# A change to a kernel

A Trainium2 kernel in raw Bass. Each change is traced through the code before it is run; then its result is given, and at the end why.

## The inputs

From the reference program:

~~~python
D_MODEL = 1024
BATCH = 1
SEQ = 256
DEPTH = 2
HEAD_DIM = 64
N_SB = 6
N_DSA = 6
N_IDX = 8
IDX_DIM = 64
TOPK_MAX = 256
N_HG = 4
HG_DK = 128
HG_DV = 64
D_FF = 4 * D_MODEL
ROPE_THETA = 500000.0
ROT_DIM = HEAD_DIM // 4
Q_BLOCK = 128
HG_CHUNK = 64
EPS = 1e-6
F_MIN = 1e-12
NEG = -1e30
W_SB = N_SB * HEAD_DIM
W_DSA = N_DSA * HEAD_DIM
W_HF = N_HG * HG_DK
W_HV = N_HG * HG_DV
IDX_SCALE = (IDX_DIM * N_IDX) ** -0.5
SPLITS = (W_SB, W_SB, W_SB,
          W_DSA, HEAD_DIM, HEAD_DIM,
          N_IDX * IDX_DIM, IDX_DIM, N_IDX,
          W_HF, W_HF, W_HV, W_HV,
          D_MODEL, D_MODEL, D_MODEL)
D_IN = sum(SPLITS)
DEPTH_2 = 1
MEM_LEN = 256
GRID_W = 64
NA_HEADS = D_MODEL // (2 * HEAD_DIM)
NA_WIN_ROWS = 8
NA_WIN_COLS = 16
DIL_PAIRS = ((128, 1), (512, 4), (2048, 16))
DIL_GROUPS = len(DIL_PAIRS)
DIL_HEADS_PER_GROUP = D_MODEL // (4 * HEAD_DIM)
DIL_HEADS = DIL_GROUPS * DIL_HEADS_PER_GROUP
DIL_BLOCK = 128
MEM_HEADS = 4
T5_BUCKETS = 32
T5_MAX_DIST = 1024
def setup_inputs(seed=0):
    out = dict(first_inputs(seed))
    for name, value in second_inputs(seed + 1).items():
        if name != "x":
            out[name + "_2"] = value
    return out
def setup_inputs(seed=0):
    import zlib
    import numpy as np
    out = dict(_drawn_inputs(seed))
    spreads = {}
    factors = {'norm_mix': 3.234,
     'qn_dsa': 5.829,
     'kn_dsa': 6.961,
     'hgrn_lb': 3.562,
     'hgrn_onorm': 4.469,
     'g_mix_2': 8.0,
     'qk_gain_2': 4.251,
     't5_table_2': 4.041,
     'g_mem_2': 8.0,
     'b_r1_2': 64.0,
     'b_r2_2': 34.768,
     'na_rpb_2': 4.558,
     'g_ffn_2': 8.0}
    for name, (base, spread) in spreads.items():
        noise = np.random.default_rng([zlib.crc32(name.encode()), seed]).standard_normal(out[name].shape)
        drawn = base * np.exp(spread * noise) if base else spread * noise
        out[name] = jnp.asarray(drawn.astype(out[name].dtype))
    for name, factor in factors.items():
        out[name] = (out[name] * factor).astype(out[name].dtype)
    return out
~~~

## The kernel

This version passes the check below. Parts that the changes do not touch are left out, as marked.

~~~python
import math
from contextlib import ExitStack
import numpy as np
import concourse.bass as bass
from concourse import mybir
F32 = mybir.dt.float32
U32 = mybir.dt.uint32
ALU = mybir.AluOpType
ACT = mybir.ActivationFunctionType
AX = mybir.AxisListType
P = 128
T = 256
NT = T // P
D = 1024
KD = D // P
DEPTH = 2
HD = 64
# ... lines 18 to 20 left out
N_SB, N_DSA, N_IDX, N_HG, HG_DV, HG_CHUNK = 6, 6, 8, 4, 64, 64
# ... lines 22 to 33 left out
D_FF = 4 * D
# ... lines 35 to 45 left out
MSLOTS = 12
# ... lines 47 to 53 left out
PT_NEEDS = (5, 5, 6, 6, 2, 2, 2, 3, 3, 3, 4, 1)
DIL_UNITS, NA_UNITS = 4, 12
PT_GAIN = (0, 0, 1, 1, 2, 2, 2, 3, 3, 3, 4, 5)
# ... lines 57 to 63 stand in the diff
    c = [(n, "w_mem_kv_2", 0, 0, w) if n == "kv" else (n, "w_in", 0, COL[{"d": "dq", "si": "sv"}.get(n, n)], w)
         for n, w, _ in projections(l)]
    c += [(("g", j), "w_in", 0, COL["gsb"] + 512 * j, 512) for j in range(6)]
# ... lines 67 to 78 left out
        for kind, v in (("dl", u), ("dn", u - 1), ("dt", u - 2), ("dp", u - 3)):
# ... lines 80 to 83 left out
GATE_ORDER = ("m1", "m2", "m5", "m6", "m7", "m3", "m4")
def block2_steps():
# ... lines 86 to 107 left out
    for u in range(6, 19):
        four = unit(u)
# ... lines 110 to 125 left out
ROW_PLACE = {"m1": ("ty0", 0), "m5": ("ty0", 1), "m2": ("tx0", 0), "m6": ("tx0", 1), "m3": ("tx1", 0), "m7": ("tx1", 1),
             "m4": ("ty1", 0)}
ROW_STARTS = {"m1": "ty0", "m2": "tx0", "m7": "tx1", "m4": "ty1"}
ROW_ENDS = {"m5": "ty0", "m6": "tx0", "m3": "tx1", "m4": "ty1"}
WO_ORDER = (("m1", "m5", "m2", "m6", "m7", "m3", "m4"), GATE_ORDER)
# ... lines 131 to 137 stand in the diff
    def g(n=1):
# ... lines 139 to 152 stand in the diff
    att = attn_steps(N_DSA // 2 * NT)
    at = 0
    for j in range(LEVELS):
        n = 3 if j < 4 else 2
        s.append(("lm", j))
# ... lines 158 to 171 left out
class Banks:
# ... lines 173 to 177 left out
    def give(self, key, long=False, told=True):
        if long:
            b = RING + self.long_turn % 2
            self.long_turn += 1
        else:
            b = self.turn % self.ring
            self.turn += 1
        self.give_at(key, b, told)
    def give_at(self, key, b, told=True):
        assert key not in self.at, key
# ... lines 188 to 193 left out
        b, _, f = self.at[key]
        return self.full_sem[b], f + 1
    def freed(self, key):
        b, u, _ = self.at[key]
        return self.free_sem[b], u + 1
    def before(self, key):
        b, u, _ = self.at[key]
        return self.free_sem[b], u
def build(nc, a, out):
    ctx = ExitStack()
    with ctx:
# ... lines 205 to 207 left out
        def sem(name):
            return ctx.enter_context(nc.semaphore(name))
        CW = a["c_main"].shape[1]
# ... lines 211 to 214 left out
        hT = sb("hT", [P, KD, T])
        small = sb("small", [P, 512])
        REGION = 27712
        region = sb("region", [P, REGION + CW])
        cst = region[:, REGION:REGION + CW]
        class Cutter:
            def __init__(self, tile, end, at=0):
                self.tile, self.end, self.at = tile, end, at
            def cut(self, *dims):
                n = math.prod(dims)
                v = self.tile[:, self.at:self.at + n]
                self.at += n
                assert self.at <= self.end, self.at
                if len(dims) == 2:
                    v = v.rearrange("p (a b) -> p a b", a=dims[0])
                elif len(dims) == 3:
                    v = v.rearrange("p (a b c) -> p a b c", a=dims[0], b=dims[1])
                return v
# ... lines 233 to 271 left out
        A = Cutter(region, REGION)
        sqT, skT, sv = A.cut(3, T), A.cut(3, T), A.cut(NT, 384)
# ... lines 274 to 284 left out
        hqT = A.cut(N_HG, T)
        at_f = A.at
        fT = A.cut(N_HG, T)
# ... lines 288 to 292 left out
        sbL = A.cut(N_SB, 384)
# ... lines 294 to 301 left out
        at_hsg = A.at
        hsg = [Cutter(region, REGION, at_hsg + 256 * j).cut(T) for j in range(2)]
        A.at += 768
        gT = A.cut(24, T)
# ... lines 306 to 316 left out
        M = Cutter(region, REGION)
        hid = M.cut(NF, T)
        at_corners = M.at
        corners = [M.cut(8, P) for _ in range(2)]
# ... lines 321 to 342 left out
        own_flat = own_slot[:, :, :].rearrange("p k n -> p (k n)")
# ... lines 344 to 349 left out
        def prb2(u):
            if u % 3 == 0:
                return (own_flat if u < DIL_UNITS else hT_flat)[:, 0:1536]
            return xn2_flat[:, 0:1536] if u % 3 == 1 else PP[:, 0, 1536:3072]
        own_quarters = own_flat.rearrange("p (j k n) -> p j k n", j=4, k=4)
        low_quarters = Cutter(region, REGION).cut(2, 4, 256)
# ... lines 356 to 363 stand in the diff
        p_corners = Cutter(region, slot_at(7), slot_at(6) + 2048).cut(8, 256)
        def oT2(c):
# ... lines 366 to 381 left out
        eight = fine[3][:, :, 0:8]
# ... lines 383 to 406 left out
        bank_full = [sem(f"bank{b}_full") for b in range(8)]
        bank_free = [sem(f"bank{b}_free") for b in range(8)]
        slot_full = [sem(f"slot{j}_full") for j in range(MSLOTS)]
        (x_late_loaded, first_half_loaded, down_chunk_used, consts_loaded, x_loaded, first_loaded, eps_set, act_step, dve_step, ss_ready, ffn_squared, ffn_summed,
         rs_ready, diag_ready, log1p_ready, exp_z_ready, sp_ready, sba_ready, head_sums, head_std, R_ready, sig_ready, f_ready,
         logf_ready, level_exponents, level_exps, level_ready, o_sums, o_std, og_ready, rel_used, rowmax_ready,
         exps_ready, probs_ready, probsT_used, gates_ready, mix_ready, hid_ready, lb_shifted, lb_exps,
         mem_loaded, kv_stored, kv_loaded, dense_turned, dense_hT, t5_loaded, t5_masked, t5_stored, t5_copied, bias_loaded, seg_squared, seg_sums, seg_std, seg_normed,
# ... lines 415 to 421 stand in the diff
             "exps_ready probs_ready probsT_used gates_ready mix_ready hid_ready lb_shifted lb_exps "
             "mem_loaded kv_stored kv_loaded dense_turned dense_hT t5_loaded t5_masked t5_stored t5_copied bias_loaded seg_squared seg_sums seg_std seg_normed "
             "router_shifted router_exps gates_made gateT_ready gate_stored aT_ready sig2_ready "
# ... lines 425 to 431 stand in the diff
        chunk_at = {c[0]: n for n, c in enumerate(chunks)}
        arrive, slot_total = [], [0] * MSLOTS
        for n, c in enumerate(chunks):
            slot_total[n % SLOTS] += 16 * len(COLUMNS.get(c[0][1], ())) or 16 * {"w_br": 3, "w_down": 2}.get(c[2], 1)
            arrive.append((slot_full[n % SLOTS], slot_total[n % SLOTS]))
# ... lines 437 to 441 left out
        def slot(n):
            return ring[:, n % SLOTS, :, :]
        def by_expert(q, g):
            return q > 0 and not (q == QUADS - 1 and g > 0)
        bk = Banks(bank_full, bank_free)
        last_use = [None] * NCH
        def used(chunk, key):
            last_use[chunk_at[chunk]] = bk.full(key)
# ... lines 450 to 457 stand in the diff
            bk.give((l, "d", 0))
            give_turns(l, "hT", 1)
            bk.give((l, "d", 1))
            used((l, "d"), (l, "d", 1))
            for n, _, w in projections(l)[1:-4]:
# ... lines 463 to 467 left out
                if n in ("iq", "hi"):
# ... lines 469 to 472 left out
                    for part in (("iq",) if n == "iq" else ("hi", "hg")):
                        used((l, part), (l, "ty1", fam))
                elif n != "hg":
                    for m in range(w):
# ... lines 477 to 495 stand in the diff
                elif s[0] == "z":
                    for h in (2 * s[1], 2 * s[1] + 1):
                        bk.give((l, "z", h))
# ... lines 499 to 672 left out
        N_MIX, N_MEM, N_MLP, N_P, N_FFN = (0, 3), 1, (2, 4), 5, 6
        ACT_TURNS = {n: (0, 1) if n in (N_MIX[1], N_P) else (0, 2) for n in range(N_FFN)}
        def hid_done(l, tile):
            return hid_ready, 16 * l + 2 * (tile // 4 + 1)
        def up_weights(l, c):
# ... lines 678 to 689 stand in the diff
                w = slot(chunk_at[(l, "iq")])
                return [[w[:, 4 * kh:4 * kh + 4, 256 * fh:256 * fh + 256] for kh in range(2)] for fh in range(2)]
            return [[slot(chunk_at[(l, n)])[:, 4 * kh:4 * kh + 4, 0:256] for kh in range(2)] for n in ("hi", "hg")]
        def row_weight_sums(l, c):
            a21 = row_weights(l, c)[1][0]
# ... lines 695 to 700 left out
        def p_weight_sums_at(c):
            a21 = p_weights(c)[1][0]
            three = (own_flat[:, 0:1024], aux_flat[:, 1024:2048], own_flat[:, 3072:4096]) if c == 5 else \
                (PP[:, 0, 0:1024], PP[:, 1, 0:1024], aux_flat[:, 0:1024])
            s1, s2, s4 = [v.rearrange("p (k n) -> p k n", k=4) for v in three]
# ... lines 706 to 713 left out
        def wo_weight_sums(l, n):
            a21 = wo_weights(l, n)[1][0]
# ... lines 716 to 728 left out
        def load_chunk(queue, m):
# ... lines 730 to 732 left out
            if j != HALVES:
                flat = wslot[j].rearrange("p k n -> p (k n)")
                dst = flat.rearrange("p (e f) -> p e f", e=4)
            g, piece = c // 4, c % 4
            if by_expert(q, g):
                rows = a[("w1_2", "w3_2", "w2_2")[g]][0, 4 * q + piece].rearrange("(p k) n -> p (k n)", p=P)
                if j != HALVES:
                    queue.dma_start(flat, rows).then_inc(exp_arrive[m][0], 16)
                    return
                src = rows.rearrange("p (e f) -> p e f", e=4)
            elif g < 2 and q == 0:
                w = a[("w1_2", "w3_2")[g]][0, es].rearrange("e (c k p) n -> p c e k n", p=P, c=4)
                dst = dst.rearrange("p e (k n) -> p e k n", k=2)
                for e in range(4):
                    queue.dma_start(dst[:, e], w[:, piece, e]).then_inc(exp_arrive[m][0], 16)
# ... lines 748 to 766 left out
        def load_expert(queue, q, ex):
            src = a[("w1_2", "w3_2", "w2_2")[q % 3]][0, bass.ds(ex, 1), :, :].rearrange("e (k p) n -> p (e k) n", p=P)
            dst = wslot[q]
            if q % 3 == 2:
                dst = dst.rearrange("p k n -> p (k n)").rearrange("p (k n) -> p k n", k=4)
# ... lines 772 to 886 left out
        def _(pe):
# ... lines 888 to 894 left out
            def arrived(chunk):
                n = chunk_at[chunk]
                pe.wait_ge(*arrive[n])
                return slot(n)
            def wait_freed(keys):
                last = {}
                for k in keys:
                    s, v = bk.freed(k)
                    last[bk.bank(k)] = max(v, last.get(bk.bank(k), 0))
                for b in sorted(last):
                    pe.wait_ge(bank_free[b], last[b])
# ... lines 906 to 919 left out
            def feature_major(key, w, act, halves=(0, 1)):
                b = bank_of(key) if 0 in halves else psum[bk.bank(key)]
                for k in range(4 * halves[0], 4 * halves[-1] + 4):
                    t = mm(b[:, 0:T], w[:, k, :], act[:, k, :], start=(k == 0), stop=(k == KD - 1))
                if 1 in halves:
                    full(t, key)
# ... lines 926 to 998 left out
            def row_products(l, c):
                (a11, a12), (a21, a22) = row_weights(l, c)
                (b11, b12), (b21, b22) = raw_quarters()
                s1, s2, s3, s4 = row_weight_sums(l, c)
                r1, r2, r3, r4 = [gate_rows_sums[0][:, j] for j in range(4)]
                for part in (("iq",) if c == "iq" else ("hi", "hg")):
                    arrived((l, part))
                for n, m in enumerate(GATE_ORDER):
# ... lines 1007 to 1010 left out
                    if 2 <= n < 6:
                        pe.wait_ge(row_quarter_sums, 8 * l + 4 * ROW_SEVENS.index(c) + n - 1)
# ... lines 1013 to 1020 left out
            def p_product(c, m):
                (a11, a12), (a21, a22) = p_weights(c)
                (b11, b12), (b21, b22) = h_quarters()
                s1, s2, s3, s4 = p_weight_sums_at(c)
                r1, r2, r3, r4 = [p_row_sums_at[:, j] for j in range(4)]
# ... lines 1026 to 1032 left out
                if 2 <= n < 6:
                    pe.wait_ge(p_quarter_sums, 4 * P_SEVENS.index(c) + n - 1)
# ... lines 1035 to 1042 left out
            def wo_product(l, n, m):
                (a11, a12), (a21, a22) = wo_weights(l, n)
                (b11, b12), (b21, b22) = mix_quarters()
                s1, s2, s3, s4 = wo_weight_sums(l, n)
                r1, r2, r3, r4 = [wo_row_sums_at[:, j] for j in range(4)]
# ... lines 1048 to 1062 left out
                if m in ROW_ENDS:
                    full(t, (l, ROW_ENDS[m], "wo", n))
            def gate_product(l, c, t2, m):
# ... lines 1066 to 1083 stand in the diff
                b = psum[bk.bank((l, {"ux": "gx", "uy": "gy"}[name], c, t2))][:, P * place:P * place + P]
                for k in range(4):
                    t = mm(b, left[:, k, P * t2:P * t2 + P], right[:, k, :], start=(k == 0), stop=(k == 3))
# ... lines 1087 to 1089 left out
            for l in range(DEPTH):
# ... lines 1091 to 1115 left out
                for s in MIX:
# ... lines 1117 to 1123 left out
                    elif kind == "rt":
                        pe.wait_ge(R_ready, l + 1)
                        b, c = bank_of(key), s[1]
                        for i in range(NT):
# ... lines 1128 to 1138 stand in the diff
                            for g in range(DIL_G):
                                b = bank_of((2, "t5", g))
                                t = mm(b[0:4, :], t5_tab[:, 4 * g:4 * g + 4], t5_onehot[:, 512 * g:512 * g + 512],
# ... lines 1142 to 1149 stand in the diff
                        for hh, r in enumerate(rows):
                            t = mm(b[hh][:, T:T + P], skT[r, c, P:T], sqT[r, c, P:T], start=False, stop=True)
# ... lines 1152 to 1175 left out
                    elif kind == "ix":
                        i, j = s[1], s[2]
                        if i == 0 and j == 0:
                            wait_freed([(l, "rt", c) for c in range(9)])
# ... lines 1180 to 1189 left out
                    elif kind == "hl" and s[1] < LAST:
                        j = s[1]
                        half = HG_CHUNK >> (j - 1)
# ... lines 1193 to 1210 left out
                    elif kind == "ho":
                        pe.wait_ge(rows_copied, 2 * l + 2)
                        wait_freed([(l, "hj"), (l, "hx"), (l, "hl", LAST, 0), (l, "hl", LAST, 1)])
# ... lines 1214 to 1554 left out
        def _(act):
            A_ = nc.scalar.activation
            steps = [0]
            def link(ins):
                ins.then_inc(act_step, 1)
                steps[0] += 1
                act.wait_ge(act_step, steps[0])
            def read(key):
                act.wait_ge(*bk.full(key))
                return psum[bk.bank(key)]
            def free(ins, key):
                ins.then_inc(bank_free[bk.bank(key)], 1)
# ... lines 1567 to 1584 left out
            def seg_square(j):
# ... lines 1586 to 1599 left out
                dst = (squares if j else mem_squares)[:, 0:NT * w].rearrange("p (i f) -> p i f", i=NT)
                A_(dst, src, ACT.Square).then_inc(seg_squared, 1)
            def seg_sqrt(j):
                nh = segments[j][2]
                act.wait_ge(seg_sums, j + 1)
                A_(seg_sd[:, :, 0:nh], seg_ss[:, :, 0:nh], ACT.Sqrt, bias=eps_c, scale=1.0 / HD).then_inc(seg_std, 1)
            def attention(at, kind, u):
                segs, i, _ = at.duos[u]
                U, w = at.first + u, P * at.tiles(u) * len(at.duos[u][0])
                if kind == "dl":
                    if len(at.parts(u)) > 1:
                        act.wait_ge(rowmax_ready, at.in_parts(u))
                    for hh in range(2):
                        if len(at.parts(u)) == 1:
                            act.wait_ge(*bk.freed((at.tag, "dl", u, 0, hh)))
# ... lines 1615 to 1629 left out
            def row_m1(l, c):
                A_(row_corners[:, 6, :], read((l, "ty0", c))[:, 0:256], ACT.Copy).then_inc(row_m1_copied, 1)
                act.wait_ge(*bk.freed((l, "ty1", c)))
                return row_corners[:, 0:4, :].rearrange("p (f i) n -> p f i n", f=2)
            act.wait_ge(eps_set, 1)
            for l in range(DEPTH):
# ... lines 1636 to 1644 left out
                A_(sd14, ss14, ACT.Sqrt, bias=eps_c, scale=1.0 / HD).then_inc(head_std, 1)
                four = row_m1(l, "iq")
# ... lines 1647 to 1655 left out
                four = row_m1(l, "hh")
# ... lines 1657 to 1659 left out
                for i in range(NT):
                    A_(hsg[i], four[:, 1, i, :], ACT.Sigmoid, scale=r_[i]).then_inc(sig_ready, 1)
# ... lines 1662 to 1671 left out
                for s in MIX:
                    kind, key = s[0], (l,) + s
                    if kind == "g":
                        if l == 0 and s[1] == 0:
# ... lines 1676 to 1686 stand in the diff
                    elif kind == "gs":
                        n = 24 - LATE_GATES
# ... lines 1689 to 1705 stand in the diff
                        free(A_(RT[:, s[1], :], read(key)[:, 0:T], ACT.Copy), key)
                    elif kind == "z":
                        for h in (2 * s[1], 2 * s[1] + 1):
                            t = A_(sbL[:, h, :], read((l, "z", h))[:, 0:384], ACT.Abs)
                        link(t)
                        two = sbL[:, 2 * s[1]:2 * s[1] + 2, :]
                        A_(two, two, ACT.Exp, scale=-1.0).then_inc(exp_z_ready, 1)
                    elif kind == "ln":
# ... lines 1714 to 1718 left out
                        A_(fT, fT, ACT.Ln).then_inc(logf_ready, 1)
                    elif kind == "u":
                        two = sbL[:, 2 * s[1]:2 * s[1] + 2, :]
                        for h in (2 * s[1], 2 * s[1] + 1):
                            act.wait_ge(*bk.freed((l, "u", h)))
# ... lines 1724 to 1744 left out
                    elif kind == "on":
                        act.wait_ge(o_sums, l + 1)
                        A_(sd8, ss8, ACT.Sqrt, bias=eps_c, scale=1.0 / HD).then_inc(o_std, 1)
# ... lines 1748 to 1751 left out
                for n in range(2):
                    if n:
                        act.wait_ge(wo_added, 2 * l + 1)
                    A_(row_corners[:, 6, :], read((l, "ty0", "wo", n))[:, 0:256], ACT.Copy).then_inc(wo_m1_copied, 1)
                norm(N_MLP[l])
                tiles = hid.rearrange("p (c f t) n -> p c t f n", f=2, t=2)
                for n in range(16):
                    c, t2 = n // 2, n % 2
                    A_(corners[t2][:, 6, :], read((l, "uy", c, t2))[:, 0:P], ACT.Copy).then_inc(m1_copied, 1)
                    act.wait_ge(*bk.freed((l, "uy", c, t2)))
                    four = corners[t2][:, 0:4, :]
                    link(A_(four, four, ACT.Relu))
                    A_(tiles[:, c, t2], four.rearrange("p (f i) t -> p f (i t)", f=2), ACT.Square).then_inc(hid_ready, 1)
# ... lines 1765 to 1771 left out
            for st in B2:
                if st[0] == "p" and st[3] == 1 and P_ORDER.index(st[1]) % 2 == 0:
                    projected(st[1], st[2])
                elif st[0] == "pk":
# ... lines 1776 to 1778 left out
                    four = p_corners[:, 0:4, :].rearrange("p (f i) n -> p f i n", f=2)
# ... lines 1780 to 1846 left out
        def _(dve):
            V = nc.vector
            steps = [0]
            def link(ins):
                ins.then_inc(dve_step, 1)
                steps[0] += 1
                dve.wait_ge(dve_step, steps[0])
            def read(key):
                dve.wait_ge(*bk.full(key))
                return psum[bk.bank(key)]
            def free(ins, key):
                ins.then_inc(bank_free[bk.bank(key)], 1)
            def own(key):
                dve.wait_ge(*bk.freed(key))
            def bc(ap, dims):
                return ap.broadcast_to([P] + dims)
# ... lines 1863 to 2032 left out
            def p_row_quarter_sums():
# ... lines 2034 to 2036 left out
                r1, r2, r3, r4 = [p_row_sums_at[:, j] for j in range(4)]
# ... lines 2038 to 2041 left out
            def p_weight_sums(c):
                dve.wait_ge(*arrive[chunk_at[(2, ("p", c))]])
                (a11, a12), (a21, a22) = p_weights(c)
                s1, s2, s3, s4 = p_weight_sums_at(c)
# ... lines 2046 to 2051 left out
                V.tensor_tensor(s4, a12, s2, ALU.subtract).then_inc(p_quarter_sums, 1)
            def p_corner_sums(c):
# ... lines 2054 to 2057 left out
                eight = p_corners.rearrange("p (a b) n -> p a b n", a=2)
                pairs = p_corners.rearrange("p (a b) n -> p a b n", b=2)
# ... lines 2060 to 2068 left out
            def wo_sums(l, m):
                (b11, b12), (b21, b22) = mix_quarters()
                r1, r2, r3, r4 = [wo_row_sums_at[:, j] for j in range(4)]
                if m in (1, 2, 4, 5):
                    if m == 1:
                        dve.wait_ge(*arrive[chunk_at[(l, ("wo", 0))]])
                    (a11, a12), (a21, a22) = wo_weights(l, 0)
                    s1, s2, s3, s4 = wo_weight_sums(l, 0)
# ... lines 2077 to 2083 left out
                elif m == 3:
                    dve.wait_ge(mix_ready, KD * l + 4)
                    V.tensor_tensor(r1, b12, b11, ALU.subtract).then_inc(wo_row_sums, 1)
                elif m == 7:
                    dve.wait_ge(mix_ready, KD * l + 8)
                    dve.wait_ge(wo_row_sums, 4 * l + 1)
                    V.tensor_tensor(r2, b22, r1, ALU.subtract).then_inc(wo_row_sums, 1)
                    V.tensor_tensor(r3, b22, b12, ALU.subtract).then_inc(wo_row_sums, 1)
                    dve.wait_ge(wo_row_sums, 4 * l + 2)
                    V.tensor_tensor(r4, r2, b21, ALU.subtract).then_inc(wo_row_sums, 1)
            def second_wo_sums(l):
                dve.wait_ge(*arrive[chunk_at[(l, ("wo", 1))]])
                (a11, a12), (a21, a22) = wo_weights(l, 1)
                s1, s2, s3, s4 = wo_weight_sums(l, 1)
                V.tensor_tensor(s1, a21, a22, ALU.add).then_inc(wo_quarter_sums, 1)
                dve.wait_ge(wo_quarter_sums, 8 * l + 5)
                V.tensor_tensor(s2, s1, a11, ALU.subtract).then_inc(wo_quarter_sums, 1)
                V.tensor_tensor(s3, a11, a21, ALU.subtract).then_inc(wo_quarter_sums, 1)
                dve.wait_ge(wo_quarter_sums, 8 * l + 6)
                V.tensor_tensor(s4, a12, s2, ALU.subtract).then_inc(wo_quarter_sums, 1)
            def wo_corner_sums(l, n):
                dve.wait_ge(wo_m1_copied, 2 * l + n + 1)
                eight = row_corners.rearrange("p (a b) n -> p a b n", a=2)
                pairs = row_corners.rearrange("p (a b) n -> p a b n", b=2)
# ... lines 2108 to 2118 left out
                four = row_corners[:, 0:4, :].rearrange("p (f i) n -> p f i n", f=2)
                for i in range(NT):
# ... lines 2121 to 2137 stand in the diff
                link(V.tensor_tensor(r1, b12, b11, ALU.subtract))
                link(V.tensor_tensor(r2, b22, r1, ALU.subtract))
# ... lines 2140 to 2160 stand in the diff
                dve.wait_ge(*hid_done(l, 17 + 2 * c4))
                if c4 >= 2:
                    dve.wait_ge(down_chunk_used, 7 * l + c4 - 1)
                (a11, a12), (a21, a22) = down_rows(c4)
# ... lines 2165 to 2175 left out
                V.tensor_tensor(asum[:, 4], a12, a22, ALU.subtract).then_inc(sums_ready, 1)
# ... lines 2177 to 2189 left out
            for l in range(DEPTH):
# ... lines 2191 to 2196 left out
                for i in range(NT):
                    dve.wait_ge(*bk.freed((l, "d", i)))
# ... lines 2199 to 2226 left out
                for k in (0, 4):
                    t = V.tensor_tensor(hT[:, k:k + 4, :], hR[:, k:k + 4, :], bc(rsb, [4, T]), ALU.mult)
                free(t, (l, "rsb"))
                own((l, "rsb"))
                gate_weight_sums(l, "hf")
# ... lines 2232 to 2241 stand in the diff
                    seg_norm(0)
                for s in MIX:
# ... lines 2244 to 2252 stand in the diff
                            free(V.tensor_tensor(t5_rows[:, cs], read(key)[0:4, :], t5_rows[:, cs], ALU.add), key)
                            own(key)
                            V.tensor_copy(t5_rows[:, cs], t5_rows[:, cs]).then_inc(t5_masked, 1)
                    elif kind == "ln":
                        for c in range(3):
# ... lines 2258 to 2265 left out
                            V.tensor_tensor(two, two, bc(sbmask.unsqueeze(1), [2, 384]), ALU.mult).then_inc(sp_ready, 1)
# ... lines 2267 to 2269 left out
                    elif kind == "hp":
                        for m in range(N_HG):
                            if m < 2:
                                dve.wait_ge(seven_sigmoids, 6 * l + m + 1)
# ... lines 2274 to 2277 left out
                        V.tensor_scalar(fT, fT, F_MIN, None, ALU.max).then_inc(f_ready, 1)
# ... lines 2279 to 2286 left out
                    elif kind == "ix":
                        i, j = s[1], s[2]
                        n = l * 16 + 8 * i + j
                        dve.wait_ge(*bk.freed(key))
# ... lines 2291 to 2310 left out
                    elif kind == "lv":
                        j, e = s[1], E[s[1] % 2]
                        if j < 2:
                            dve.wait_ge(*bk.full((l, "rt", 8)))
                        elif j == 2:
                            dve.wait_ge(*bk.full((l, "hx")))
                        else:
                            dve.wait_ge(*bk.full((l, "hl", j - 2, 0)))
# ... lines 2319 to 2331 left out
                        else:
                            half = HG_CHUNK >> (j - 1)
# ... lines 2334 to 2343 left out
                    elif kind == "lm":
                        j, e = s[1], E[s[1] % 2]
                        dve.wait_ge(level_exps, l * LEVELS + j + 1)
                        if j == LAST:
                            V.tensor_tensor(KF[:, :, 0, :], fT[:, :, 0:P], kT[:, :, 0:P], ALU.mult)
                            V.tensor_tensor(KF[:, :, 1, ::-1], fT[:, :, P:T], kT[:, :, P:T], ALU.mult)
                            V.tensor_tensor(e, e, hqT, ALU.mult).then_inc(level_ready, 1)
                            continue
                        half = P if j == 0 else HG_CHUNK >> (j - 1)
# ... lines 2353 to 2363 left out
                    elif kind == "hl":
                        j, hp = s[1], s[2]
# ... lines 2366 to 2373 left out
                        half = HG_CHUNK >> (j - 1)
                        src = read(key)[:, :].rearrange("p (h i m c) -> p h i m c", h=N_HG, i=NT, c=half)
                        for i in range(NT):
                            dst = attT[:, :, i, :].rearrange("p h (m s c) -> p h m s c", s=2, c=half)[:, :, :, 1, :]
                            msk = hgmask[:, j - 1, i, :].rearrange("p (m c) -> p m c", c=half).unsqueeze(1)
                            t = V.copy_predicated(dst, bc(msk, [N_HG, HG_CHUNK // half, half]).bitcast(U32), src[:, :, i])
                        free(t, key)
# ... lines 2381 to 2387 stand in the diff
                        dve.wait_ge(*bk.freed(key))
                        link(V.tensor_tensor(og2, og, og, ALU.mult))
# ... lines 2390 to 2400 left out
                for m in range(KD):
                    y = ymul[m % 2]
                    if m % 4 == 0:
                        dve.wait_ge(seven_sigmoids, 6 * l + 4 + m // 2)
# ... lines 2405 to 2694 left out
~~~

## The check

Each version is built for the chip and then run in the instruction-level simulator with its race detector on. The run must end, and the outputs must be finite and agree with the reference within bounds. A version can fail by a data race, a semaphore race, a deadlock, NaN or inf, wrong values, a read of memory that it has not written, or a refusal by the build. The simulator fills memory that was never written with NaN and refuses most reads of bytes that still belong to an earlier tile. The race detector takes semaphore waits and drains, with what follows from them, as order. Queue order serves between TensorE's matmuls and transposes, except in the row-tile case below; on another engine it does not order a compute instruction's write after an earlier compute instruction's read, whatever the distance. It also counts as data races, when nothing orders them, two engines on one PSUM bank and 32-partition quadrant, reads included; two matmuls from different row tiles of one tiling mode into one bank and quadrant; and two Pool instructions in which different Q7 cores both read or both write the same 16 partitions, the cores being counted from each operand's start partition. A wait on an engine's compute instruction covers its earlier compute instructions. Most reads of SBUF or PSUM bytes last written under another tensor's name are refused, padding included.

## Change 1, to the kernel above

~~~diff
--- before.py
+++ after.py
@@ -57,7 +57,6 @@
 PROJ = (("d", 512, 2), ("iq", 512, 2), ("kv", 512, 2), ("hi", 256, 2), ("hg", 256, 2), ("si", 456, 2),
         ("hf", 512, 4), ("hq", 512, 4), ("sk", 384, 3), ("sq", 384, 3))
 COLUMNS = {"d": (("dq", 448), ("ik", 64)), "si": (("sv", 384), ("dv", 64), ("iw", 8))}
-FM = {n: (n, w - 1) for n, _, w in PROJ[-4:]}
 def projections(l):
     return [p for p in PROJ if l == 0 or p[0] != "kv"]
 def chunks_of_layer(l):
@@ -131,7 +130,12 @@
 TURNS_AT = "m7"
 LEVELS = 7
 LAST = LEVELS - 1
-SEVENS = ("hf", 4, 5)
+SEVENS = ("hf", "hq", "skq", 4, 5)
+SEVEN_TILES = {"hf": 2, "hq": 2, "skq": 3, 4: 2, 5: 2}
+SIGMOIDS = ("hf", 4, 5)
+def seven_no(c, t2):
+    return sum(SEVEN_TILES[b] for b in SEVENS[:SEVENS.index(c)]) + t2
+SEVEN_UNITS = seven_no(SEVENS[-1], SEVEN_TILES[SEVENS[-1]])
 GATE_STARTS, GATE_ENDS = {"m1": "gy", "m2": "gx"}, {"m3": "gx", "m4": "gy"}
 def mixer_steps():
     gates = iter([("g", m) for m in range(24 - LATE_GATES)])
@@ -139,14 +143,18 @@
         return [next(gates) for _ in range(n)]
     def gm(c, t2, *products):
         return [("gm", c, t2, m) for m in products]
+    def whole(c, t2):
+        return gm(c, t2, *GATE_ORDER)
+    def corners(c, t2):
+        return [("gc", c, t2), ("gf", c, t2)]
     s = []
-    s += gm("hf", 0, *GATE_ORDER) + [("gc", "hf", 0), ("gf", "hf", 0)]
-    s += gm("hf", 1, *GATE_ORDER) + [("gc", "hf", 1), ("gf", "hf", 1), ("hq", 0)]
-    s += [("rt", c) for c in range(9)] + [("hj",)] + [("hq", m) for m in range(1, 4)]
-    s.append(("hp",))
+    s += whole("hf", 0) + corners("hf", 0) + [("gw", "skq", 0)] + whole("hf", 1)
+    s += [("rt", c) for c in range(9)] + [("hj",)] + corners("hf", 1) + [("gw", "skq", 1)]
+    s += whole("hq", 0) + corners("hq", 0) + whole("hq", 1) + corners("hq", 1) + [("hp",)]
     half = N_IDX // 2
-    s += [("ix", 0, j) for j in range(half)] + [("sk", 0)] + [("ix", 0, j) for j in range(half, N_IDX)] + [("tk", 0)]
-    s += [("sk", m) for m in (1, 2)] + [("sq", m) for m in range(3)] + [("t5",)]
+    s += whole("skq", 0) + [("ix", 0, j) for j in range(half)] + corners("skq", 0)
+    s += whole("skq", 1) + [("ix", 0, j) for j in range(half, N_IDX)] + [("tk", 0)] + corners("skq", 1)
+    s += whole("skq", 2) + corners("skq", 2) + [("t5",)]
     s += [("ix", 1, j) for j in range(N_IDX)] + [("tk", 1)]
     s += [("z", c) for c in range(3)] + g(2) + [("ln",)] + g(2)
     s += [("u", c) for c in range(3)] + g(2) + [("hs",), ("lv", 0), ("lv", 1), ("o", 0), ("o", 1)] + g() + [("o", 2)]
@@ -356,8 +364,14 @@
         prT_quarter = Cutter(region, REGION, at_prT).cut(4, 256)
         row_corners = Cutter(region, REGION, at_RT).cut(8, 256)
         gate_rows_sums = [Cutter(region, REGION, at).cut(4, 4, P) for at in (at_os, at_R)]
+        own_three = own_flat[:, 0:3072].rearrange("p (j k n) -> p j k n", j=2, k=4)
+        sbL_quarter = sbL.rearrange("p h w -> p (h w)")[:, 0:1536].rearrange("p (k n) -> p k n", k=4)
+        hsg_both = Cutter(region, REGION, at_hsg).cut(512)
         gate_corners = [Cutter(region, REGION, at_f + 1024 + 1024 * j).cut(8, P) for j in range(2)]
         gT_flat = gT.rearrange("p m t -> p (m t)")
+        head_corners = [gT_flat[:, 1024 * j:1024 * j + 1024].rearrange("p (a t) -> p a t", a=8) for j in range(2)]
+        def seven_corners(c, t2):
+            return head_corners[t2 % 2] if c == "skq" else gate_corners[t2]
         t5_onehot, t5_tab = gT_flat[0:32, 2048:3584], gT_flat[0:32, 5120:5132]
         t5_rows = gT_flat[0:4, 3584:5120]
         p_row_sums_at = xn2_flat.rearrange("p (j k t) -> p j k t", j=4, k=4)
@@ -415,7 +429,7 @@
          router_shifted, router_exps, gates_made, gateT_ready, gate_stored, aT_ready, sig2_ready,
          dense_rows, out_stored, na_stored, zeros_set, picks_made, pick_ready, put0_ready, h_rows_ready, overflow_known, experts_up, dense_step, expert_chunk_used, sums_done,
          sums_ready, neg_rs_ready, up_sums_ready, h_sums_ready, m1_copied, last_half_loaded, row_quarter_sums, raw_row_sums, row_m1_copied, rows_copied, row_corners_used, wo_quarter_sums, wo_row_sums, wo_m1_copied, wo_added, p_quarter_sums, p_row_sums, p_m1_copied, p_rows_copied,
-         quarter_sums_ready, row_sums_ready, seven_m1_copied, seven_sigmoids) = [sem(n) for n in (
+         quarter_sums_ready, row_sums_ready, seven_m1_copied, seven_sigmoids, heads_copied, hq_made) = [sem(n) for n in (
              "x_late_loaded first_half_loaded down_chunk_used consts_loaded x_loaded first_loaded eps_set act_step dve_step ss_ready ffn_squared ffn_summed "
              "rs_ready diag_ready log1p_ready exp_z_ready sp_ready sba_ready head_sums head_std R_ready sig_ready f_ready "
              "logf_ready level_exponents level_exps level_ready o_sums o_std og_ready rel_used rowmax_ready "
@@ -425,7 +439,7 @@
              "dense_rows out_stored na_stored zeros_set "
              "picks_made pick_ready put0_ready h_rows_ready overflow_known experts_up dense_step expert_chunk_used sums_done "
              "sums_ready neg_rs_ready up_sums_ready h_sums_ready m1_copied last_half_loaded row_quarter_sums raw_row_sums row_m1_copied rows_copied row_corners_used wo_quarter_sums wo_row_sums wo_m1_copied wo_added p_quarter_sums p_row_sums p_m1_copied p_rows_copied "
-             "quarter_sums_ready row_sums_ready seven_m1_copied seven_sigmoids").split()]
+             "quarter_sums_ready row_sums_ready seven_m1_copied seven_sigmoids heads_copied hq_made").split()]
         gate_row = [sem(f"gate_row{j}") for j in range(2)]
         chunks = chunks_of_layer(0) + chunks_of_layer(1) + chunks_of_block2()
         NCH = len(chunks)
@@ -450,8 +464,8 @@
         def give_turns(l, name, half):
             for j in (2 * half, 2 * half + 1):
                 bk.give((l, name, j))
-        def seven_chunk(c):
-            return c if c in FM else ("g", c)
+        def seven_chunks(c):
+            return ("sk", "sq") if c == "skq" else (c,) if c in ("hf", "hq") else (("g", c),)
         for l in range(DEPTH):
             if l == 0:
                 give_turns(l, "hT", 0)
@@ -477,19 +491,18 @@
                         bk.give((l, n, m))
                     used((l, n), (l, n, w - 1))
             for s in MIX:
-                if s[0] in ("rt", "hj", "ix", "hl", "hx", "ho", "oht", "o") or s[0] in FM:
+                if s[0] in ("rt", "hj", "ix", "hl", "hx", "ho", "oht", "o"):
                     bk.give((l,) + s)
-                    if s in FM.values():
-                        used((l, s[0]), (l,) + s)
                 elif s[0] == "g":
                     bk.give((l,) + s, long=s[1] in BESIDE_HEADS)
                     if s[1] % 4 == 3:
                         used((l, ("g", s[1] // 4)), (l,) + s)
                 elif s[0] == "gm":
                     if s[3] in GATE_STARTS:
-                        bk.give((l, GATE_STARTS[s[3]]) + s[1:3])
-                    if s[2:] == (1, GATE_ORDER[-1]):
-                        used((l, seven_chunk(s[1])), (l, "gy", s[1], 1))
+                        bk.give((l, GATE_STARTS[s[3]]) + s[1:3], long=s[1:3] in (("hf", 1), ("skq", 1)))
+                    if s[2:] == (SEVEN_TILES[s[1]] - 1, GATE_ORDER[-1]):
+                        for part in seven_chunks(s[1]):
+                            used((l, part), (l, "gy") + s[1:3])
                 elif s[0] == "t5" and l == 0:
                     for g in range(DIL_G):
                         bk.give((2, "t5", g))
@@ -678,12 +691,18 @@
             w = slot(chunk_at[(l, ("up", c))])
             return [[w[:, 4 * kh:4 * kh + 4, 256 * fh:256 * fh + 256] for kh in range(2)] for fh in range(2)]
         def gate_weights(l, c):
-            w = slot(chunk_at[(l, seven_chunk(c))])
+            if c == "skq":
+                return [[slot(chunk_at[(l, n)])[:, 4 * kh:4 * kh + 4, 0:384] for kh in range(2)] for n in ("sk", "sq")]
+            w = slot(chunk_at[(l, seven_chunks(c)[0])])
             return [[w[:, 4 * kh:4 * kh + 4, 256 * fh:256 * fh + 256] for kh in range(2)] for fh in range(2)]
         def gate_sums(l, c):
             own_, a21 = own_quarters, gate_weights(l, c)[1][0]
             if c in ("hf", 4):
                 return own_[:, 0], own_[:, 1], a21, own_[:, 2]
+            if c == "hq":
+                return own_[:, 3], low_quarters[:, 0], a21, prT_quarter
+            if c == "skq":
+                return sbL_quarter, own_three[:, 0], a21, own_three[:, 1]
             return own_[:, 3], low_quarters[:, 0], a21, low_quarters[:, 1]
         def row_weights(l, c):
             if c == "iq":
@@ -1066,18 +1085,20 @@
                 (a11, a12), (a21, a22) = gate_weights(l, c)
                 (b11, b12), (b21, b22) = h_quarters()
                 s1, s2, s3, s4 = gate_sums(l, c)
-                r1, r2, r3, r4 = [gate_rows_sums[c not in FM][:, j] for j in range(4)]
+                r1, r2, r3, r4 = [gate_rows_sums[c in (4, 5)][:, j] for j in range(4)]
+                n = 4 * (len(SEVENS) * l + SEVENS.index(c))
                 left, right = {"m1": (a11, b11), "m2": (a12, b21), "m3": (s4, b22), "m4": (a22, r4),
                                "m5": (s1, r1), "m6": (s2, r2), "m7": (s3, r3)}[m]
                 if t2 == 0:
                     if m == "m1":
                         if c == "hf":
                             wait_freed([(l, "rsb")])
-                        arrived((l, seven_chunk(c)))
+                        for part in seven_chunks(c):
+                            arrived((l, part))
                     elif m == "m5" and c in ("hf", 4):
                         pe.wait_ge(row_sums_ready, 2 * l + 1 + (c == 4))
                     if m in GATE_ORDER[2:6]:
-                        pe.wait_ge(quarter_sums_ready, 12 * l + 4 * SEVENS.index(c) + GATE_ORDER.index(m) - 1)
+                        pe.wait_ge(quarter_sums_ready, n + (3 if c == "skq" and m == "m6" else GATE_ORDER.index(m) - 1))
                 if m in GATE_STARTS:
                     bank_of((l, GATE_STARTS[m], c, t2))
                 name, place = UP_PLACE[m]
@@ -1128,11 +1149,6 @@
                             t = turn(b[:, i * P:(i + 1) * P], R[:, i, 2 * c:2 * c + 2, :].rearrange("p h d -> p (h d)"),
                                      ident)
                         full(t, key)
-                    elif kind in FM:
-                        rows = [slice(HD * hh, HD * hh + HD) for hh in range(2)]
-                        if s[1] == 0:
-                            w = arrived((l, kind))
-                        feature_major(key, w[:, :, P * s[1]:P * s[1] + P], hT)
                     elif kind == "t5":
                         if l == 0:
                             pe.wait_ge(t5_loaded, 48)
@@ -1142,8 +1158,8 @@
                                        start=True, stop=True)
                                 full(t, (2, "t5", g))
                     elif kind == "z":
-                        c = s[1]
-                        wait_freed([(l, n, c) for n in ("sq", "sk")])
+                        c, rows = s[1], [slice(HD * hh, HD * hh + HD) for hh in range(2)]
+                        pe.wait_ge(heads_copied, 3 * l + c + 1)
                         b = [bank_of((l, "z", 2 * c + hh)) for hh in range(2)]
                         for hh, r in enumerate(rows):
                             mm(b[hh][:, 0:T], skT[r, c, 0:P], sqT[r, c, :], start=True, stop=False)
@@ -1676,11 +1692,25 @@
                             act.wait_ge(t5_stored, 16)
                         free(A_(gT[:, s[1], :], read(key)[:, 0:T], ACT.Copy), key)
                     elif kind == "gc":
-                        A_(gate_corners[s[2]][:, 6, :], read((l, "gy") + s[1:])[:, 0:P], ACT.Copy).then_inc(seven_m1_copied, 1)
+                        A_(seven_corners(*s[1:])[:, 6, :], read((l, "gy") + s[1:])[:, 0:P], ACT.Copy).then_inc(seven_m1_copied, 1)
+                    elif s[:2] == ("gf", "hq"):
+                        t2 = s[2]
+                        act.wait_ge(*bk.freed((l, "gy", "hq", t2)))
+                        if t2 == 0:
+                            act.wait_ge(row_corners_used, l + 1)
+                        else:
+                            act.wait_ge(hq_made, 2 * l + 1)
+                        A_(hsg_both, gate_corners[t2][:, 0:4, :].rearrange("p m t -> p (m t)"), ACT.Sigmoid).then_inc(sig_ready, 1)
+                    elif s[:2] == ("gf", "skq"):
+                        t2 = s[2]
+                        act.wait_ge(*bk.freed((l, "gy", "skq", t2)))
+                        halves = seven_corners("skq", t2)[:, 0:4, :].rearrange("p (f i) t -> p f (i t)", f=2)
+                        A_(skT[:, t2, :], halves[:, 0], ACT.Copy)
+                        A_(sqT[:, t2, :], halves[:, 1], ACT.Copy, scale=HD ** -0.5).then_inc(heads_copied, 1)
                     elif kind == "gf":
                         c, t2 = s[1:]
                         act.wait_ge(*bk.freed((l, "gy", c, t2)))
-                        dst = fT if c in FM else gT[:, 4 * c:4 * c + 4, :]
+                        dst = fT if c == "hf" else gT[:, 4 * c:4 * c + 4, :]
                         A_(dst.rearrange("p (f t) n -> p t f n", f=2)[:, t2],
                            gate_corners[t2][:, 0:4, :].rearrange("p (f i) t -> p f (i t)", f=2), ACT.Sigmoid
                            ).then_inc(seven_sigmoids, 1)
@@ -1689,17 +1719,6 @@
                         for m in range(n):
                             act.wait_ge(*bk.freed((l, "g", m)))
                         A_(gT[:, 0:n, :], gT[:, 0:n, :], ACT.Sigmoid).then_inc(gates_ready, 1)
-                    elif kind == "hq":
-                        m = s[1]
-                        if m < 2:
-                            act.wait_ge(row_corners_used, l + 1)
-                        else:
-                            act.wait_ge(*bk.freed((l, "hq", m - 2)))
-                        A_(hsg[m % 2], read(key)[:, 0:T], ACT.Sigmoid).then_inc(sig_ready, 1)
-                    elif kind == "sk":
-                        free(A_(skT[:, s[1], :], read(key)[:, 0:T], ACT.Copy), key)
-                    elif kind == "sq":
-                        free(A_(sqT[:, s[1], :], read(key)[:, 0:T], ACT.Copy, scale=HD ** -0.5), key)
                     elif kind == "rt" and s[1] % 2 == 0:
                         if s[1] == 0:
                             act.wait_ge(row_corners_used, l + 1)
@@ -2121,17 +2140,26 @@
                     xs = x[:, i, 512 * n:512 * n + 512].rearrange("p (f n) -> p f n", f=2)
                     t = V.tensor_tensor(xs, four[:, :, i, :], xs, ALU.add)
                 t.then_inc(wo_added, 1)
-            def gate_weight_sums(l, c):
-                dve.wait_ge(*arrive[chunk_at[(l, seven_chunk(c))]])
+            def gate_weight_sums(l, c, part=None):
+                for n in seven_chunks(c):
+                    dve.wait_ge(*arrive[chunk_at[(l, n)]])
                 (a11, a12), (a21, a22) = gate_weights(l, c)
                 s1, s2, s3, s4 = gate_sums(l, c)
-                n = 12 * l + 4 * SEVENS.index(c)
+                n = 4 * (len(SEVENS) * l + SEVENS.index(c))
+                if part == 1:
+                    dve.wait_ge(quarter_sums_ready, n + 2)
+                    V.tensor_tensor(s2, s1, a11, ALU.subtract).then_inc(quarter_sums_ready, 1)
+                    dve.wait_ge(quarter_sums_ready, n + 3)
+                    V.tensor_tensor(s4, a12, s2, ALU.subtract).then_inc(quarter_sums_ready, 1)
+                    return
                 V.tensor_tensor(s1, a21, a22, ALU.add).then_inc(quarter_sums_ready, 1)
                 dve.wait_ge(quarter_sums_ready, n + 1)
-                V.tensor_tensor(s2, s1, a11, ALU.subtract).then_inc(quarter_sums_ready, 1)
+                if part is None:
+                    V.tensor_tensor(s2, s1, a11, ALU.subtract).then_inc(quarter_sums_ready, 1)
                 V.tensor_tensor(s3, a11, a21, ALU.subtract).then_inc(quarter_sums_ready, 1)
-                dve.wait_ge(quarter_sums_ready, n + 2)
-                V.tensor_tensor(s4, a12, s2, ALU.subtract).then_inc(quarter_sums_ready, 1)
+                if part is None:
+                    dve.wait_ge(quarter_sums_ready, n + 2)
+                    V.tensor_tensor(s4, a12, s2, ALU.subtract).then_inc(quarter_sums_ready, 1)
             def gate_row_sums(late):
                 (b11, b12), (b21, b22) = h_quarters()
                 r1, r2, r3, r4 = [gate_rows_sums[late][:, j] for j in range(4)]
@@ -2140,21 +2168,26 @@
                 V.tensor_tensor(r3, b22, b12, ALU.subtract)
                 V.tensor_tensor(r4, r2, b21, ALU.subtract).then_inc(row_sums_ready, 1)
             def gate_corner_sums(l, c, t2):
-                n = 6 * l + 2 * SEVENS.index(c) + t2
-                if n >= 2:
-                    dve.wait_ge(seven_sigmoids, n - 1)
+                if c == "hq":
+                    dve.wait_ge(seven_sigmoids, 6 * l + t2 + 1)
+                elif c == "skq":
+                    if t2 == 2:
+                        dve.wait_ge(heads_copied, 3 * l + 1)
+                elif (l, c) != (0, "hf"):
+                    dve.wait_ge(seven_sigmoids, 6 * l + 2 * SIGMOIDS.index(c) + t2 - 1)
+                four = seven_corners(c, t2)
                 x_, y_ = read((l, "gx", c, t2)), read((l, "gy", c, t2))
-                eight = gate_corners[t2].rearrange("p (a b) t -> p a b t", a=2)
-                pairs = gate_corners[t2].rearrange("p (a b) t -> p a b t", b=2)
+                eight = four.rearrange("p (a b) t -> p a b t", a=2)
+                pairs = four.rearrange("p (a b) t -> p a b t", b=2)
                 m5, m4 = y_[:, P:2 * P], y_[:, 2 * P:3 * P]
-                dve.wait_ge(seven_m1_copied, n + 1)
-                link(V.tensor_tensor(eight[:, :, 0, :], bc(gate_corners[t2][:, 6, :].unsqueeze(1), [2, P]),
+                dve.wait_ge(seven_m1_copied, SEVEN_UNITS * l + seven_no(c, t2) + 1)
+                link(V.tensor_tensor(eight[:, :, 0, :], bc(four[:, 6, :].unsqueeze(1), [2, P]),
                                      x_[:, 0:T].rearrange("p (a t) -> p a t", a=2), ALU.add))
-                free(V.tensor_tensor(eight[:, :, 1, :], bc(gate_corners[t2][:, 4, :].unsqueeze(1), [2, P]),
+                free(V.tensor_tensor(eight[:, :, 1, :], bc(four[:, 4, :].unsqueeze(1), [2, P]),
                                      x_[:, T:2 * T].rearrange("p (a t) -> p a t", a=2), ALU.add), (l, "gx", c, t2))
                 own((l, "gx", c, t2))
                 V.tensor_tensor(pairs[:, 0:2, 1, :], eight[:, :, 1, :], bc(m5.unsqueeze(1), [2, P]), ALU.add)
-                free(V.tensor_tensor(gate_corners[t2][:, 2, :], gate_corners[t2][:, 5, :], m4, ALU.subtract),
+                free(V.tensor_tensor(four[:, 2, :], four[:, 5, :], m4, ALU.subtract),
                      (l, "gy", c, t2))
             def down_sums(l, c4):
                 dve.wait_ge(*arrive[chunk_at[(l, ("down", c4))]])
@@ -2232,10 +2265,11 @@
                 row_corner_sums(l, "hh")
                 gate_row_sums(0)
                 for i in range(NT):
-                    dve.wait_ge(sig_ready, 6 * l + i + 1)
+                    dve.wait_ge(sig_ready, 4 * l + i + 1)
                     t = V.scalar_tensor_tensor(out=hgs[:, i, :], in0=row_corners[:, 2 + i, :],
                                                scalar=rs[:, N_MIX[l], i:i + 1], in1=hsg[i], op0=ALU.mult, op1=ALU.mult)
                 t.then_inc(row_corners_used, 1)
+                gate_weight_sums(l, "hq")
                 if l == 0:
                     lower_bounds()
                     seg_sum(0)
@@ -2244,9 +2278,12 @@
                     kind, key = s[0], (l,) + s
                     if kind == "rt" and s[1] % 2 == 1:
                         free(V.tensor_copy(RT[:, s[1], :], read(key)[:, 0:T]), key)
-                    elif kind == "hq":
-                        dve.wait_ge(sig_ready, 6 * l + s[1] + 3)
-                        free(V.tensor_tensor(hqT[:, s[1], :], read(key)[:, 0:T], hsg[s[1] % 2], ALU.mult), key)
+                    elif s[:2] == ("gf", "hq"):
+                        t2 = s[2]
+                        dve.wait_ge(sig_ready, 4 * l + t2 + 3)
+                        V.tensor_tensor(hqT.rearrange("p (f t) n -> p t f n", f=2)[:, t2],
+                                        gate_corners[t2][:, 0:4, :].rearrange("p (f i) t -> p f (i t)", f=2),
+                                        hsg_both.rearrange("p (f n) -> p f n", f=2), ALU.mult).then_inc(hq_made, 1)
                     elif kind == "t5" and l == 0:
                         for g in range(DIL_G):
                             key, cs = (2, "t5", g), slice(512 * g, 512 * g + 512)
@@ -2381,7 +2418,7 @@
                     elif kind == "gt":
                         gate_row_sums(1)
                     elif kind == "gw":
-                        gate_weight_sums(l, s[1])
+                        gate_weight_sums(l, *s[1:])
                     elif kind == "gc":
                         gate_corner_sums(l, *s[1:])
                     elif kind == "ho":
~~~

### Trace

1. Hunks in order.
- `FM` goes. `SEVENS` becomes ("hf","hq","skq",4,5), with tile counts, `SIGMOIDS` and `seven_no`.
- `mixer_steps` replaces the hq/sk/sq steps by seven-product units and adds `("gw","skq",0)` and `("gw","skq",1)`.
- New views: `own_three`, `sbL_quarter`, `hsg_both`, `head_corners` (gT 0..2047).
- Semaphores `heads_copied` and `hq_made` are added.
- Bank giving: units (hf,1) and (skq,1) take the long banks, and chunk last uses change.
- `gate_weights` and `gate_sums` gain hq and skq. The PE waits are renumbered.
- The FM branch of PE goes, and z waits on `heads_copied`.
- ACT: `gc` targets, new `gf` for hq and skq, old hq/sk/sq branches removed.
- DVE: split weight sums, new corner waits, sig_ready stride 4, hq sums before MIX, new hq multiply.

2. `quarter_sums_ready`. DVE order is hf, hq, skq part 0, skq part 1, then 4 and 5. In layer 0 hf gives 1..4 and hq 5..8. For skq n=8: part 0 gives s1=9 and s3=10; part 1 waits 10, gives s2=11, waits 11, gives s4=12. PE order is m1,m2,m5,m6,m7,m3,m4. m5 waits 9 (s1), m6 waits 11 (s2), m7 waits 11 (s3 was 10), m3 waits 12 (s4). Layer 1 starts at 20 = 4*5, so hf's waits are 21..24. Every operand is covered.

3. Does s3 destroy a21 too early? `s3` is a21 itself, in the sq slot. s1 reads a21, then the wait for n+1 passes, then s3 writes. s2 needs only s1 and a11, s4 only a12 and s2. No PE product takes raw a21. Each skq quarter is [128,4,384]; `sbL_quarter` is 1536 = 4*384 and `own_three` is 2*4*384 = 3072. Shapes agree.

4. Do the sums overlap live ones? hf holds own quarters 0..2 (0..3071), hq holds own 3 (3072..4095), low 0..1023 and `prT_quarter`. skq part 0 writes only sbL and the slot. Part 1 writes own 0..3071 after DVE `gc` of (hf,1), which read both banks of (hf,1) as full; those fulls follow all hf products. hq sums follow `row_corner_sums(l, "hh")`, hence PE's completion there. sqT/skT lie on low 0..1535: ACT writes them after `freed((l,"gy","skq",t2))`, later than PE's hq products. This holds.

5. Corner buffers for hq. DVE waits seven_sigmoids 6l+t2+1: hf tile 0 is the first and tile 1 the second sigmoid of the layer. ACT's copy into index 6 follows ACT's own wait for (gy,hf,t2) freed, which covers DVE's reads. For c=4 the index is 6l+1+t2. The hq sigmoid reads are covered by DVE's wait on sig_ready, and DVE's own multiply read by intervening linked steps. In layer 1 hf waits 5 and 6, the two tiles of gate block 5 of layer 0.

6. sig_ready and hsg. Per layer: 2 hgs sigmoids plus 2 hq = 4. DVE waits 4l+1, 4l+2, then 4l+3, 4l+4. ACT t2=0 waits row_corners_used l+1, which covers DVE's hsg reads; t2=1 waits hq_made 2l+1, so `hsg_both` is read before it is overwritten. Its 512 words are exactly the two hsg tiles. The multiply's corners reach DVE through bank_free, ACT and sig_ready. Operands are [P,2,256] on all sides, and `hqT` tile f*2+t2 matches the 256-column feature halves.

7. Does `hp` write over gate_corners[1] while the hq multiply reads it? The lines of hp that write, but for the `F_MIN` one on fT, and the cuts after fT, are left out. gate_corners[0] is covered by the link in the next unit. The rest is not decidable here.

8. head_corners. Tile 2 reuses buffer 0: DVE waits heads_copied 3l+1, incremented by the second copy of tile 0, and a wait covers the earlier skT copy. ACT's index 6 write follows its freed wait for tile 0. Could ACT step g 0 write gT 0..255 after ACT itself read it in (gf,skq,2)? Same-queue order is no answer. z for c=2 waits on PE for heads_copied 3l+3, ACT reads that z bank as full, and g 0 comes after. The path exists. The t5 areas start at 2048, clear of 0..2047.

9. z operands. skT[:,c] and sqT[:,c] come from the f halves: gate_weights puts sk in row 0 and sq in row 1, and columns 128*t2 give tile t2. The scale HD**-0.5 remains on sqT. `rows` is now defined in the z branch, which still uses it.

10. seven_m1_copied. `seven_no(5,2)` = 2+2+3+2+2 = 11 units per layer. Steps issue hf 0,1, hq 0,1, skq 0..2, so waits run 1..7, and layer 1 begins at 12. seven_sigmoids remains 6 per layer, so the hp and mix waits still fit.

11. Banks. (hf,1) sits on the two long banks while the nine rt turns and hj pass, and its corners come afterwards. skq 0 takes two ring banks, ix 0..3 four more; with two long banks out of eight the ring has six, so ix 4 reuses a skq 0 bank. DVE reaches corners skq 0 right after ix 3, before it needs ix 4, so no cycle. (skq,1) on long banks needs (hf,1) freed, long done. Per PSUM rules, one `first_mm` matmul clears the whole bank's bits on the quadrants it writes, but the placed products each finish their k loop before the next starts, so no open sum is hit.

12. Chunks. DVE at `gw skq 0` waits for sq (index 9 in layer 0). `SLOTS` is not printed; with four or more, the slot's former chunk was used before MIX. Even with three it would be hf, which PE finishes on long banks without DVE. The last use of sk and sq is (gy,skq,2), after all PE and DVE uses.

13. Does r1..r4 at `at_os` survive from hf to skq 2, across rt, ix and tk? It now lives longer, as does sbL. The cuts around `at_os` and the scratch of tk are left out, so no overlap can be shown.

14. A same-engine check: the Trainium skill's Vector engine page says the pipeline drain does not make a read after write safe. hqT is read by `lm` only after `level_exps`, an ACT signal fed by later DVE work, so the multiply is covered.

15. Forecast: all printed counts, shapes and orders close. The riskiest new access is ACT's gT write at g 0 over head_corners[0], closed by `pe.wait_ge(heads_copied, 3 * l + c + 1)` ahead of the z banks. What is left is the unprinted aliasing around `at_os` and after fT. A pass is expected.

Verdict before the run: it passes the check (chance of passing: 80 in 100).

### Result

The version passed the check. It also gave the right result on a Trainium2 chip.

## Why change 1 passed

A near version deadlocked:

~~~text
DeadlockException: Deadlock detected!
simulate(): machine quiescent with 18 timeline(s) still parked — deadlock:
  core 0 I-549: parked on SemWait { wait: SyncWait { sync_type: semaphore, id: 174, ant_name: Some("t5_masked"), wait_mode: sem_ge_imm, wait_value: Some(3), wait_reg: None }, receive_overhead_ns: 8 }
  core 0 I-6652: parked on SemWait { wait: SyncWait { sync_type: semaphore, id: 101, ant_name: Some("bank1_full"), wait_mode: sem_ge_imm, wait_value: Some(6), wait_reg: None }, receive_overhead_ns: 8 }
[cut]
~~~

From that version to this one:

~~~diff
--- before.py
+++ after.py
@@ -500,5 +500,5 @@
                 elif s[0] == "gm":
                     if s[3] in GATE_STARTS:
-                        bk.give((l, GATE_STARTS[s[3]]) + s[1:3], long=s[1:3] == ("skq", 1))
+                        bk.give((l, GATE_STARTS[s[3]]) + s[1:3], long=s[1:3] in (("hf", 1), ("skq", 1)))
                     if s[2:] == (SEVEN_TILES[s[1]] - 1, GATE_ORDER[-1]):
                         for part in seven_chunks(s[1]):
~~~

The place most easily broken is the two banks of ("hf", 1). `mixer_steps` issues `whole("hf", 1)`, then nine `rt` turns and `hj`, and only then `corners("hf", 1)`, whose `gc` on DVE frees `gy` and `gx`. Every engine follows that order. The line `long=s[1:3] in (("hf", 1), ("skq", 1))` keeps both banks out of the ring, so the ten later gives do not meet them.

The near version makes only ("skq", 1) long. The long banks are `RING` and `RING + 1` of eight, so the ring has at most six; `self.ring` itself is not printed. With six, `gy` and `gx` of ("hf", 1) take two, `rt` 0 to 3 take four, and `rt` 4 takes `gy`'s bank. PE then waits for a bank that only the later `gc` frees, while DVE waits for the full signal of `rt` 5 and never reaches `gc`. The message shows a wait on `bank1_full` for 6, likely such a read of an `rt` bank; the pair is not named. The `t5_masked` wait for 3 is likely downstream, since `t5` comes later in the step order. The rule is in the code: a held bank must be freed by a step that precedes its next giving's readers in the order of every engine that the freeing needs.

The trace in hindsight. Step 11 decided it: (hf,1) "sits on the two long banks while the nine rt turns and hj pass, and its corners come afterwards". It did not trace what the ring would do otherwise, which the near version shows. Recounted: ten ring gives between the products and the corners, 11 seven-product units per layer, and `quarter_sums_ready` at 20 when layer 1 starts.

Steps 7 and 13 left aliasing open on unprinted lines; the passing run settles that the checker finds no conflict there. Step 12 rested on the unprinted `SLOTS`, step 11 on a ring of six, and step 14 on a `level_exps` chain whose feeding lines are left out. The chip's right result shows one correct outcome, not every ordering.

To carry over. When a change moves the step that frees a PSUM bank behind other steps that draw from the same ring, count the gives between and check that the bank's next user is not needed before the freeing step in any engine's order.
